# A change to a kernel

A Trainium2 kernel in Tile. Each change is traced through the code before it is run; then its result is given, and at the end why.

## The inputs

From the reference program:

~~~python
D_MODEL = 1024
BATCH = 1
SEQ = 1024
DEPTH = 2
GRID_W = 64
CTX_LEN = 256
N_MIXERS = 2
EPS = 1e-6
RET_HEADS = 4
RET_DK = 256
RET_DV = 512
RET_QK = RET_HEADS * RET_DK
RET_V = RET_HEADS * RET_DV
RET_IN = 2 * RET_QK + 2 * RET_V
RET_CHUNK = 128
ROPE_BASE = 10000.0
LRU_WIDTH = 1280
LRU_BLOCKS = 10
LRU_BW = LRU_WIDTH // LRU_BLOCKS
CONV_W = 4
LRU_C = 8.0
N_RET = (DEPTH + 1) // 2
N_LRU = DEPTH // 2
kernel_name = "hybrid_retention_rglru_prefix_dit"
_drawn_inputs = setup_inputs
def setup_inputs(seed: int = 0) -> dict:
    key = jax.random.key(seed)
    ks = jax.random.split(key, 24)
    f32 = jnp.float32
    nrm = lambda k, shape, s: jax.random.normal(k, shape, f32) * s
    x = nrm(ks[0], (BATCH, SEQ, D_MODEL), 1.0)
    c = nrm(ks[1], (BATCH, D_MODEL), 1.0)
    ctx = nrm(ks[2], (BATCH, CTX_LEN, D_MODEL), 1.0)
    c_ctx = nrm(ks[3], (D_MODEL,), 1.0)
    mod_w = nrm(ks[4], (DEPTH, D_MODEL, 3 * D_MODEL), D_MODEL ** -0.5)
    mod_b = nrm(ks[5], (DEPTH, 3 * D_MODEL), 0.02)
    norm_pre = 1.0 + nrm(ks[6], (DEPTH, D_MODEL), 0.02)
    norm_post = 1.0 + nrm(ks[7], (DEPTH, D_MODEL), 0.02)
    ret_w_in = nrm(ks[8], (N_RET, D_MODEL, RET_IN), D_MODEL ** -0.5)
    base = jnp.log1p(-(2.0 ** (-5.0 - jnp.arange(RET_HEADS, dtype=f32))))
    ret_log_decay = base * (1.0 + nrm(ks[9], (N_RET, 2, RET_HEADS), 0.1))
    ret_gn = 1.0 + nrm(ks[10], (N_RET, RET_V), 0.02)
    ret_w_out = nrm(ks[11], (N_RET, RET_V, D_MODEL), RET_V ** -0.5)
    lru_w_in = nrm(ks[12], (N_LRU, D_MODEL, 2 * LRU_WIDTH), D_MODEL ** -0.5)
    lru_conv_w = nrm(ks[13], (N_LRU, CONV_W, LRU_WIDTH), CONV_W ** -0.5)
    lru_conv_b = nrm(ks[14], (N_LRU, LRU_WIDTH), 0.01)
    lru_w_a = nrm(ks[15], (N_LRU, 2, LRU_BLOCKS, LRU_BW, LRU_BW), LRU_BW ** -0.5)
    lru_b_a = nrm(ks[16], (N_LRU, 2, LRU_WIDTH), 0.01)
    lru_w_x = nrm(ks[17], (N_LRU, 2, LRU_BLOCKS, LRU_BW, LRU_BW), LRU_BW ** -0.5)
    lru_b_x = nrm(ks[18], (N_LRU, 2, LRU_WIDTH), 0.01)
    a_pow_c = jax.random.uniform(ks[19], (N_LRU, 2, LRU_WIDTH), f32, 0.9, 0.999)
    a_base = a_pow_c ** (1.0 / LRU_C)
    lru_lambda = jnp.log(a_base) - jnp.log1p(-a_base)
    lru_w_out = nrm(ks[20], (N_LRU, LRU_WIDTH, D_MODEL), LRU_WIDTH ** -0.5)
    return {"x": x, "c": c, "ctx": ctx, "c_ctx": c_ctx,
            "mod_w": mod_w, "mod_b": mod_b, "norm_pre": norm_pre, "norm_post": norm_post,
            "ret_w_in": ret_w_in, "ret_log_decay": ret_log_decay, "ret_gn": ret_gn, "ret_w_out": ret_w_out,
            "lru_w_in": lru_w_in, "lru_conv_w": lru_conv_w, "lru_conv_b": lru_conv_b,
            "lru_w_a": lru_w_a, "lru_b_a": lru_b_a, "lru_w_x": lru_w_x, "lru_b_x": lru_b_x,
            "lru_lambda": lru_lambda, "lru_w_out": lru_w_out}
def setup_inputs(seed=0):
    import zlib
    import numpy as np
    out = dict(_drawn_inputs(seed))
    spreads = {}
    factors = {'norm_pre': 2.705,
     'norm_post': 4.145,
     'ret_gn': 15.896,
     'lru_conv_b': 5.751,
     'lru_b_a': 64.0,
     'lru_b_x': 46.96}
    for name, (base, spread) in spreads.items():
        noise = np.random.default_rng([zlib.crc32(name.encode()), seed]).standard_normal(out[name].shape)
        drawn = base * np.exp(spread * noise) if base else spread * noise
        out[name] = __import__('jax').numpy.asarray(drawn.astype(out[name].dtype))
    for name, factor in factors.items():
        out[name] = (out[name] * factor).astype(out[name].dtype)
    return out
~~~

## The kernel

This version passes the check below. Parts that the changes do not touch are left out, as marked.

~~~python
from contextlib import ExitStack
import numpy as np
import concourse.bass as bass
import concourse.tile as tile
from concourse import mybir
from concourse._compat import with_exitstack
F = mybir.dt.float32
R = mybir.dt.float32r
BF = mybir.dt.bfloat16
AF = mybir.ActivationFunctionType
ALU = mybir.AluOpType
PSUM = bass.MemoryType.PSUM
DRAM = bass.MemoryType.DRAM
P = 128
D = 1024
KT = D // P
SEQ = 1024
# ... lines 18 to 23 left out
NB = 10
# ... lines 25 to 50 left out
def hybrid_kernel(ctx: ExitStack, tc: tile.TileContext, x, cx, cst, rope, par, ldec,
                  mod0, modw, wru, wro, wlx, wlg, wgt, wlo, out):
    nc = tc.nc
    V, A, G, T, S = nc.vector, nc.scalar, nc.gpsimd, nc.tensor, nc.sync
    def pool(name, stack=ctx, space=None, side="left"):
# ... lines 56 to 73 left out
    dog = dp.tile([P, 8, NB - 2, P], F, name="dog")
# ... lines 75 to 107 left out
        def at(self, i, g, k, n=1):
# ... lines 109 to 124 left out
    def w1_split(u, w, lo=0, hi=D, on=G, hi_on=A):
# ... lines 126 to 147 left out
    def pbank(name, bufs=6):
# ... lines 149 to 180 left out
    def modulated(xts, g, bank, alloc, on_y=None):
        for k in range(KT):
# ... lines 183 to 185 left out
            modulate(ps, y, g, k, on_y if on_y and k % 2 else V, V if k % 2 else G)
# ... lines 187 to 199 left out
    def mod_mul(acc, mw):
        for kt in range(KT):
            o, a = acc[:, kt % 2, :], act[:, kt, 0:1]
# ... lines 203 to 206 left out
        V.tensor_tensor(acc[:, 0, :], acc[:, 0, :], acc[:, 1, :], ALU.add)
    def mod_cols(ps, acc):
        for s_ in range(2):
            T.matmul(ps[:, 2 * s_:2 * s_ + 2], acc[:, 0, s_ * P:(s_ + 1) * P], ones[:, 0:2], start=True, stop=True)
# ... lines 211 to 220 left out
    def mod_step(k):
        accl[k] = sp_y().rearrange("p (a b) -> p a b", a=2)
        mod_mul(accl[k], mws.pop(k))
    def mod_close(k):
        ps = psa.tile([P, 512], F, tag=("kt", "md")[bool(k)], name="ps_c")
        mod_cols(ps, accl.pop(k))
        mod_done(k, ps[:, 0:1], ps[:, 2:3])
    def modulate0(k):
        t = xT[k // 4][:, k % 4, :]
        modulate(t, t, 0, k, A, V if k == 7 else G)
# ... lines 231 to 249 left out
    warm = psa.tile([P, 512], F, tag="md", name="warm")
    for i in range(WARM):
        if i == WARM // 2:
            ps0 = psa.tile([P, 512], F, tag="kt", name="ps_c")
            mod_cols(ps0, accl.pop(0))
# ... lines 255 to 283 left out
    split_a(4, on=V)
# ... lines 285 to 328 left out
    start_order.close()
# ... lines 330 to 335 left out
    def g_piece(pool_, h, u, g, w, tag, bufs, put=S.dma_start):
# ... lines 337 to 343 left out
    def finish_g(pool_, h, u, g, ps, tag, bufs, put=S.dma_start):
# ... lines 345 to 356 left out
    with ExitStack() as st:
        ep = None
        def mod_mul1(acc, mw, k, w):
            if k == 0:
                V.tensor_scalar(acc, mw, act[:, k, w:w + 1], None, ALU.mult)
            else:
                V.scalar_tensor_tensor(acc, mw, act[:, k, w:w + 1], acc, ALU.mult, ALU.add)
        def mod_vec(layer, kind, vecs):
            accs = [ep.tile([P, D], F, tag=f"acc{w}", name="acc") for w in vecs]
            for k in range(KT):
                mw = ep.tile([P, D], F, tag="mwl", name="mwl", bufs=2)
                S.dma_start(mw, modw[layer, k * P:(k + 1) * P, kind * D:(kind + 1) * D])
                for w, acc in zip(vecs, accs):
                    mod_mul1(acc, mw, k, w)
            return accs
        def mod_sum(layer, kind, vecs, accs, lo=0, n=D, then=None):
            m, k0 = n // P, lo // P
            ps = psa.tile([P, 512], F, tag="md", name="ps_m")
            ps = ps[:, 0:4 * m].rearrange("p (w b c) -> p w b c", w=2, c=2)
            for w, acc in enumerate(accs):
                for k in range(m):
                    T.matmul(ps[:, w, k], acc[:, k * P:(k + 1) * P], ones[:, 0:2], start=True, stop=True)
            if then:
                then(lambda: mod_cols_done(layer, kind, vecs, ps, m, k0))
            else:
                mod_cols_done(layer, kind, vecs, ps, m, k0)
# ... lines 383 to 394 left out
        def decays():
            ct = ep.tile([P, 3, 2 * C], F, name="ct")
            S.dma_start(ct, cst[:, C_RELF:C_POS].rearrange("p (a b) -> p a b", a=3))
            pos = ep.tile([P, 9], F, name="pos")
            S.dma_start(pos, cst[:, C_POS:C_END])
            lg = ep.tile([P, 2 * H], F, name="lg")
            S.dma_start(lg, ldec.partition_broadcast(P))
            V.scalar_tensor_tensor(lg, lg, -1.0, lg, ALU.mult, ALU.min)
            for h in range(H):
                lf, lb = lg[:, h:h + 1], lg[:, H + h:H + h + 1]
                m = ep.tile([P, 2 * C], F, tag="m", name="m", bufs=2)
# ... lines 406 to 408 left out
                G.tensor_tensor(m, m, ct[:, 2], ALU.add)
# ... lines 410 to 414 left out
        def rates():
            sm_ = ep.tile([P, 4, 2 * NB], F, name="spl")
# ... lines 417 to 443 left out
        def finish_kq(h, g, kq, pse):
# ... lines 445 to 457 left out
            G.tensor_tensor(o2[:, 0], r[0, 0], r[1, 1], ALU.subtract)
            G.tensor_tensor(o2[:, 1], r[1, 0], r[0, 1], ALU.add)
# ... lines 460 to 472 left out
        def v_stage(h, chunks, between=None):
            un = [w1_unit(h, 4 + u) for u in range(4)]
            for c in chunks:
# ... lines 476 to 478 left out
                ev = ep.tile([P, 2, DV], F, tag="ev", name="ev", bufs=2)
# ... lines 480 to 507 left out
        st0.close()
        ep = pool("evB", st, side="right")
        accs = [mod_vec(0, 0, (1,))]
        def next_mod():
            mod_sum(0, 0, (1,), accs.pop())
            accs.append(mod_vec(0, 1, (1,)))
# ... lines 514 to 516 left out
        def ep_s(dt=F, n=512):
            return ep.tile([P, n], dt, tag="sgu", name="y", bufs=3)
# ... lines 519 to 521 left out
        g_unit(ep, 0, 2, (0, 1))
        squares(xts, lambda: ep.tile([P, D], BF, tag="sgu", name="junk", bufs=3), rstd0[:, 8:10], range(2))
        norm_x(xts, rstd0[:, 8:10])
        mod_sum(0, 1, (1,), accs.pop())
        st.pop_all().close()
        evA_st.close()
        ep = pool("evS", st, side="right")
        def rr(name="rr", dt=F):
            return ep.tile([P, 512], dt, tag="rr", name=name, bufs=8)
        def cb(shape, dt=R, name="cb"):
            return ep.tile(shape, dt, tag="cb", name=name, bufs=6)
        raws_ = [0]
        def raw_w(h, u):
# ... lines 535 to 537 left out
            else:
                raw = ep.tile([P, D], F, tag="rw", name="raw", bufs=2)
            S.dma_start(raw, wru[h, u])
            return raw
        def store(n, dst, src):
            later(n, lambda: S.dma_start(dst, src))
        def unit_cb(h, u):
            raw, wh, wl = raw_w(h, u), cb([P, D]), cb([P, D])
            w1_split(u, (raw, wh, wl), on=(V, V, G)[u % 3])
# ... lines 547 to 560 left out
        def ctx_done(h, kind, u, ps, scale=1.0):
            o = rr("ctx").rearrange("p (a b) -> p a b", a=2)
# ... lines 563 to 565 left out
            else:
                A.activation(o, ps, AF.Copy, scale=scale)
                store(1, (dk if kind == "k" else dq)[h][0], o)
                if kind == "k":
                    later(4, lambda: keys(h, 0, (o[:, 0], o[:, 1])))
        waiting = []
        def later(n, fn):
            waiting.append([n, fn])
# ... lines 574 to 580 left out
        g_piece(ep, 0, 3, 0, w, "rr", 8)
        hT.alloc(2)
        modulated(xts, 2, pbank, rr)
        g_piece(ep, 0, 3, 1, w, "rr", 8)
# ... lines 585 to 588 left out
        for nm in ("T2", "T1", "T3", "T4"):
            prods[nm] = [big([P, 4, 512], R, nm) if nm == "T4" else
                         ep.tile([P, 4, 512], R, name=nm) if nm == "T3" and i else
                         wp.tile([P, 4, 512], R, tag="tw", name=nm, bufs=5) for i in range(2)]
        def sums(k):
# ... lines 594 to 597 left out
            G.tensor_tensor(y12, y22, y12, ALU.subtract)
            V.tensor_tensor(y22, y22, y11, ALU.subtract)
            G.tensor_tensor(y21, y21, y22, ALU.subtract)
            for nm, y, on in (("T2", y22, V), ("T1", y11, V), ("T3", y12, V), ("T4", y21, G)):
# ... lines 602 to 632 left out
        class Seven:
            ORDER = ("A11", "A12", "S2", "S1", "S3", "S4", "A22", "A21")
            LO = {"A11": 1, "A12": 1, "S2": 1, "S1": 1, "S3": 1, "S4": 1, "A22": 1, "A21": 1}
# ... lines 636 to 644 left out
            def prep(self, nm):
                on = (V, G)[self.LO[nm]]
                if self.v:
                    hi, lo = cb([P, D]), cb([P, D])
                else:
                    both = cb([P, 2, 512])
                    hi, lo = both[:, 0], both[:, 1]
                self.w[nm] = hi, lo
                for n in range(0, 512 * self.slots, 512):
                    a1, a2, b1, b2 = ([q[:, n:n + 512] for q in self.q] + [None] * 3)[:4]
                    src = {"A11": a1, "A12": a2, "A21": b1, "A22": b2}.get(nm)
                    if src is None:
                        if nm == "S4":
                            src = self.s2.pop(0)
                            V.tensor_tensor(src, a2, src, ALU.subtract)
                        else:
                            src = ep.tile([P, 512], F, tag="s", name="s", bufs=4)
                            if nm == "S3":
                                V.tensor_tensor(src, a1, b1, ALU.subtract)
                            else:
                                V.tensor_tensor(src, b1, b2, ALU.add)
                            if nm == "S2":
                                V.tensor_tensor(src, src, a1, ALU.subtract)
                                self.s2.append(src)
                    h_, l_ = hi[:, n:n + 512], lo[:, n:n + 512]
                    A.activation(h_, src, AF.Copy)
                    split_l(on, l_, src, h_)
            def banks(self, nm):
                return [pbank(nm) for _ in range(self.slots)]
            def mm(self, pss, nm, bt, first=True):
                w, x = self.w[nm], prods[bt]
                for b, ps in enumerate(pss):
                    for j in range(self.slots):
                        for k in range(4):
                            for i, (w_, x_) in enumerate(((0, 0), (0, 1), (1, 0))):
                                flags = dict(start=first and j == 0 and k == 0 and i == 0, stop=k == 3 and i == 2,
                                             skip_group_check=True)
                                if self.v:
                                    o = (2 * b + j) * P
                                    T.matmul(ps[:, j * C:(j + 1) * C], x[x_][:, k, o:o + P],
                                             w[w_][:, k * C:(k + 1) * C], **flags)
                                else:
                                    T.matmul(ps, w[w_][:, k * P:(k + 1) * P], x[x_][:, k, :], **flags)
            def ctx(self, e):
                ws = [self.w[nm] for nm in (("A11", "A12"), ("A21", "A22"))[e]]
                if self.v or e == 0:
                    self.px = pbank("ps_x").rearrange("p (a b) -> p a b", a=2)
                for j in range(self.slots):
                    for k in range(KT):
                        w, kk = ws[k // 4], k % 4
                        for i, (w_, x_) in enumerate(((0, 0), (0, 1), (1, 0))):
                            flags = dict(start=k == 0 and i == 0, stop=k == KT - 1 and i == 2)
                            if self.v:
                                T.matmul(self.px[:, j], hT.seg(x_, 2, k, j * P, P), w[w_][:, kk * C:(kk + 1) * C],
                                         **flags)
                            else:
                                T.matmul(self.px[:, e], w[w_][:, kk * P:(kk + 1) * P], hT.at(x_, 2, k)[:, 0, :],
                                         **flags)
                if self.v:
                    o = rr("ev").rearrange("p (a b) -> p a b", a=2)
                    A.activation(o, self.px, AF.Copy)
                    store(1, dv[self.h][0][:, :, e * C:(e + 1) * C], o)
                elif e:
                    ctx_done(self.h, self.kind, self.u - 8 if self.kind == "g" else self.u, self.px, self.scale)
            def keep(self, pss):
                out = []
                for ps in pss:
                    out.append(rr("keep"))
                    A.activation(out[-1], ps, AF.Copy, scale=self.scale)
                return out
            def plus(self, pss, kept):
                for ps, t in zip(pss, kept):
                    if self.scale == 1.0:
                        V.tensor_tensor(t, ps, t, ALU.add)
                    else:
                        V.scalar_tensor_tensor(t, ps, self.scale, t, ALU.mult, ALU.add)
                return kept
            def use(self, nm):
                if nm == "A11":
                    self.pa = self.banks("pa")
                    self.mm(self.pa, nm, "B11")
                    self.r1 = self.keep(self.pa)
                elif nm == "A12":
# ... lines 728 to 734 stand in the diff
                elif nm == "S1":
# ... lines 736 to 741 stand in the diff
                elif nm == "S4":
                    self.mm(self.pc, nm, "B22", False)
                    self.done(0, 1, self.plus(self.pc, self.u2))
                elif nm == "A22":
                    self.mm(self.pa, nm, "T4", False)
                    self.done(1, 0, self.pa)
                else:
                    self.ctx(1)
            def done(self, i, g, ts):
                h, raw = self.h, (i, g) == (1, 0)
                if self.kind == "v":
                    for b, t in enumerate(ts):
                        if raw:
                            t, ps = rr("ev"), t
                            A.activation(t, ps, AF.Copy)
                        store(1, dv[h][1 + 2 * g + b][:, :, i * C:(i + 1) * C], t.rearrange("p (a b) -> p a b", a=2))
                elif self.kind == "g":
                    o = rr("sgu") if raw else ts[0]
                    A.activation(o, ts[0], AF.Silu)
                    for j in range(2):
                        store(1, dg[h][1 + 2 * g + j][:, self.u - 8 + i, :], o[:, j * C:(j + 1) * C])
                else:
                    self.c[i, g] = ts[0]
                    if (0, g) in self.c and (1, g) in self.c:
                        self.rotate(g, self.c[0, g], self.c[1, g])
            def rotate(self, g, ce, co):
                dst = (dk if self.kind == "k" else dq)[self.h]
                cos, sin = (cs[:, t, g * 512:(g + 1) * 512] for t in range(2))
                t0, t1 = rr("rot"), rr("rot")
                c2 = co if g else rr("rot")
                s = 1.0 if g else self.scale
                V.tensor_tensor(t0, ce, cos, ALU.mult)
                V.scalar_tensor_tensor(t1, co, s, sin, ALU.mult, ALU.mult)
                V.tensor_tensor(ce, ce, sin, ALU.mult)
                V.scalar_tensor_tensor(c2, co, s, cos, ALU.mult, ALU.mult)
                G.tensor_tensor(t0, t0, t1, ALU.subtract)
                G.tensor_tensor(ce, ce, c2, ALU.add)
                for j in range(2):
                    for e, o in enumerate((t0, ce)):
                        store(2, dst[1 + 2 * g + j][:, e, :], o[:, j * C:(j + 1) * C])
                if self.kind == "k":
                    for j in range(2):
                        later(5 + j, lambda j=j: keys(self.h, 1 + 2 * g + j, [o[:, j * C:(j + 1) * C] for o in (t0, ce)]))
        work = [Seven(h, kind, u) for h in range(1, H) for kind, u in
                (("k", 0), ("q", 2), ("v", 4), ("g", 8), ("g", 10))[:3 if h == H - 1 else 5]]
        steps = [(w, nm) for w in work for nm in Seven.ORDER]
        MP = 256
        mods = [(l, kind, vecs, lo, MP) for l, kind, vecs in ((0, 2, (0, 1)), (1, 0, (0, 1)), (1, 1, (0, 1)), (1, 2, (0,)))
                for lo in range(0, D, MP)]
        mod_steps = [(m, k) for m in mods for k in range(KT + 1)]
        mod_raw = {}
        accs = {}
        def mod_load(i):
            (l, kind, vecs, lo, n), k = mod_steps[i]
            if k < KT:
                mod_raw[i] = ep.tile([P, n], F, tag="mwl", name="mwl", bufs=3)
                A.dma_start(mod_raw[i], modw[l, k * P:(k + 1) * P, kind * D + lo:kind * D + lo + n])
# ... lines 799 to 814 stand in the diff
        seven_order.enter_context(tc.manual_schedule())
        made, room, raws_free = 0, 6, 4
        held = []
        loads = [(w, i) for w in work for i in range(4 if w.v else 2)]
        def load_raws():
            nonlocal raws_free
            while loads and raws_free:
                w, i = loads.pop(0)
                w.load(i)
                raws_free -= 1
        def preps():
            nonlocal made, room, raws_free
            while made < len(steps):
                nw, nn = steps[made]
                need = {"A11": 1, "A12": 2}.get(nn, 4) if nw.v else 4
                if nw.slots > room or len(nw.q) < need:
                    break
                nw.prep(nn)
                room -= nw.slots
                made += 1
                if nn == "A21":
                    raws_free += 4 if nw.v else 2
            load_raws()
        load_raws()
        preps()
        for si, (w, nm) in enumerate(steps):
            if made <= si:
                preps()
            w.use(nm)
            if si == len(steps) - 4:
                gate0 = w1_unit(3, 8)
            if si == len(steps) - 2:
                for i in range(2):
                    t = big([P, 4, 512], R, "hT10")
                    S.dma_start(t.bitcast(F), dh[i])
# ... lines 850 to 865 stand in the diff
                        mod_load(mod_i + 2)
            assert si + 1 < len(steps) or mod_i == len(mod_steps)
        while waiting:
            tick()
    epa_st.close()
    p3 = ExitStack()
    p2 = ExitStack()
    b2p = pool("big2", p3, side="right")
    ra = pool("retA", p2, side="right")
    def big2(shape, dt, name):
        return b2p.tile(shape, dt, tag="big2", name=name, bufs=2)
    def raw2(name, src):
        raw = ra.tile([P, 2, C], F, tag="raw2", name=name, bufs=3)
        S.dma_start(raw, src)
        return raw
    def raw4(name):
        return ra.tile([P, D], F, tag="raw4", name=name, bufs=2)
    def raw_v(h, c):
        raw = raw4("vraw").rearrange("p (a b) -> p a b", a=2)
        S.dma_start(raw, dv[h][c])
        return raw
    def load_v(h, c, raw=None, on=None):
        raw = raw_v(h, c) if raw is None else raw
        vh = ra.tile([P, 2, DV], R, tag="vh", name="vh", bufs=2)
        vl = ra.tile([P, 2, DV], R, tag="vl", name="vl", bufs=2)
        A.activation(vh, raw, AF.Copy)
        split_l(on or G, vl, raw, vh)
        return vh, vl
    def split_qk(pool_, raw, nm, bufs, on=None):
        qh = pool_.tile([P, 2, C], R, tag=nm + "h", name=nm + "h", bufs=bufs)
        ql = pool_.tile([P, 2, C], R, tag=nm + "l", name=nm + "l", bufs=bufs)
        A.activation(qh, raw, AF.Copy)
        split_l(on or G, ql, raw, qh)
        return qh, ql
    def load_q(h, c, raw=None, on=None):
        return split_qk(ra, raw2("qraw", dq[h][c]) if raw is None else raw, "q", 2, on)
    def load_kd(h, d, c, raw=None):
        if raw is None:
            raw = raw2("ktraw", dkt[h][c])
        kd = (ra if d else rc).tile([P, 2, 2, DK], R, tag="kd", name="kd")
        kh, kl = kd[:, 0], kd[:, 1]
        for tt in range(2):
            A.activation(kh[:, tt], raw[:, tt], AF.Copy, scale=kdec(h, d, tt))
            V.scalar_tensor_tensor(kl[:, tt], raw[:, tt], kdec(h, d, tt), kh[:, tt].bitcast(F),
                                   ALU.mult, ALU.subtract)
        return kh, kl
    opart, stB, stF, spB, spF = {}, {}, {}, {}, {}
    def state_half(bank, h, d, st_, e, kk, vv):
        ps = bank("g")
        n = 0
        for tt in range(2):
            for a, b in ((0, 0), (0, 1), (1, 0)):
                T.matmul(ps, kk[a][:, tt, e * P:(e + 1) * P], vv[b][:, tt, :], start=n == 0, stop=n == 5)
                n += 1
        if st_["new"]:
            V.tensor_copy(st_["t"][:, e, :], ps)
        else:
            V.scalar_tensor_tensor(st_["t"][:, e, :], st_["t"][:, e, :], cd[:, h, d:d + 1], ps, ALU.mult, ALU.add)
    def state_of(table, h):
        if h not in table:
            table[h] = {"t": big2([P, 2, DV], F, "stB") if table is stB else rc.tile([P, 2, DV], F, name="stF"),
                        "new": True}
        else:
            table[h]["new"] = False
        return table[h]
    def state_both(d):
        both = big2([P, 2, 2, DV], R, "sB") if d else first_sf.pop() if first_sf else new_sf()
        return both[:, 0], both[:, 1]
    def new_sf():
        return rc.tile([P, 2, 2, DV], R, name="sF")
    first_sf = []
    def state_split(state, d):
        sh, sl = state_both(d)
        A.activation(sh, state, AF.Copy)
        split_l(V, sl, state, sh)
        return sh, sl
    def q_state(bank, qq, ss_, qt):
        ps = bank("qs")
        n = 0
        for e in range(2):
# ... lines 946 to 957 left out
    def back_step(bank, h, i):
        c = BC[i]
        if c:
            qq = bq.pop((h, i))
# ... lines 962 to 966 left out
        if c != 1:
            kk, vv = bkv.pop((h, i))
# ... lines 969 to 995 left out
    def fwd_load(h, c, raws=(None, None)):
# ... lines 997 to 1004 left out
        on = V if (h, c) == (0, 0) else G
# ... lines 1006 to 1030 left out
    psa_st.close()
    p1.close()
# ... lines 1033 to 1060 left out
    def out_proj(s, qt, later=False):
# ... lines 1062 to 1077 left out
        if later:
# ... lines 1079 to 1081 left out
    class Finish:
# ... lines 1083 to 1102 left out
        def gate(self):
# ... lines 1104 to 1106 left out
            G.tensor_tensor(self.y, self.y, self.xt, ALU.add)
        def store(self):
            if self.t >= 2:
                G.dma_start(dx1[self.t - 2], self.y)
# ... lines 1111 to 1115 left out
    def convert(c, xn, ks=range(0, KT, 2), lo_on=(V, G), bank=bank_a, later=False):
# ... lines 1117 to 1141 left out
        if later:
# ... lines 1143 to 1178 left out
    def within(s, qt):
# ... lines 1180 to 1186 left out
        if s.c:
            op = opart.pop((s.h, s.c, qt))
# ... lines 1189 to 1258 left out
    seven_order.close()
    for si, (h, c) in enumerate(seq[1:-5], 1):
# ... lines 1261 to 1268 left out
        if si > 1:
# ... lines 1270 to 1294 left out
        cur = fwd_load(*seq[si + 1])
# ... lines 1296 to 1312 left out
    for c in range(5):
# ... lines 1314 to 1320 left out
        pieces = [lambda k=k: convert(c - 3, xnl[c - 3], (k,), (G, G)) for k in range(0, KT, 2)] if c > 2 else []
        def piece():
            if pieces:
                pieces.pop(0)()
# ... lines 1325 to 1423 left out
    p2l.close()
# ... lines 1425 to 1427 left out
    def unit(src, tag, w=D, bufs=3, dst=None, on=G, raw=None):
# ... lines 1429 to 1462 left out
    split = convert(2, xnl[2], bank=bank_m, later=True)
# ... lines 1464 to 1484 left out
    p2s.close()
# ... lines 1486 to 1503 left out
    split = convert(3, xnl[3], (4, 6), later=True)
# ... lines 1505 to 1512 left out
    last_order.close()
    p2.close()
# ... lines 1515 to 1519 left out
    def stage_x(b, done=(), both=None):
        xrp = xrps[b % 2]
        for g in (2, 0, 1):
            if g not in done:
                project_x(b, g)
        xc = wt("xc")
        def cw(j):
            return prm[:, V_CW + 4 * b + j:V_CW + 4 * b + j + 1]
        for o, i, n in ((SEQ, SEQ + GAP, CTX), (0, 0, SEQ)):
            V.tensor_scalar(xc[:, o:o + n], xrp[:, i + 2:i + 2 + n], cw(2), prm[:, V_CB + b:V_CB + b + 1],
                            ALU.mult, ALU.add)
            for j in (0, 1, 3):
                V.scalar_tensor_tensor(xc[:, o:o + n], xrp[:, i + j:i + j + n], cw(j), xc[:, o:o + n],
                                       ALU.mult, ALU.add)
        xh, xl = both or [lp.tile([P, NTOK], R, tag=f"xc{i}", name=f"xc{i}") for i in "hl"]
        def split():
            A.activation(xh, xc, AF.Copy)
            split_l(V, xl, xc, xh)
        if both:
            return xc, (xh, xl), split
        split()
        return xc, (xh, xl)
    def stage_g(b):
        w = unit(wlg[b], "wx") if b else wlg0
        gs = lp.tile([P, SEQ], F, tag="gs", name="gs", bufs=3)
        for g in range(2):
            ps = proj(w, g) if b or g else psg0[:, 0:512]
            o = gs[:, g * 512:(g + 1) * 512]
            A.activation(o, ps, AF.Sigmoid)
            V.tensor_tensor(o, ps, o, ALU.mult)
        return gs
    def gate(b, q, wg, xx, alloc=wt):
        pg = bank_g()
        for g in range(3):
            for i, (w_, x_) in enumerate(((0, 0), (0, 1), (1, 0))):
                T.matmul(pg[:, GO[g]:GO[g] + GN[g]], wg[w_][:, q * P:(q + 1) * P],
                         xx[x_][:, GO[g]:GO[g] + GN[g]], start=i == 0, stop=i == 2)
        d, isx = divmod(q, 2)
        bcol = (V_BX if isx else V_BA) + d * NB + b
        s = alloc(f"gate{q}")
        A.activation(s, pg[:, 0:NTOK], AF.Sigmoid, bias=prm[:, bcol:bcol + 1])
        return s
    def decay(b, gates, allocs=(wt, wt), between=None):
        ats = []
        for d in range(2):
            r = gates[2 * d]
            at = allocs[d]("a")
            col = d * NB + b
            A.activation(at, r, AF.Exp, scale=spc[:, 1, col:col + 1])
            A.activation(r, r, AF.Tanh, scale=spc[:, 0, col:col + 1])
            ats.append(at)
            if d == 0 and between:
                between()
        return ats
    def weigh(d, ats, gates):
        r, qd = gates[2 * d], wt("qd")
        G.tensor_tensor(qd, ats[d], ats[d], ALU.mult)
        V.scalar_tensor_tensor(r, qd, 1.0, r, ALU.add, ALU.mult)
    def stage_r1(b, xc, xx):
        wg = wgs.pop(b)
        gates = [gate(b, q, wg, xx) for q in range(4)]
        ats = decay(b, gates)
        for d in range(2):
            weigh(d, ats, gates)
            G.tensor_tensor(gates[2 * d + 1], gates[2 * d + 1], xc, ALU.mult)
        return ats, gates
    def stage_r2(b, ats, gates, gs, on=G):
        for d in range(2):
            A.activation(gates[2 * d], gates[2 * d], AF.Sqrt)
        hs = []
        for d in range(2):
            at, qd, hh = ats[d], gates[2 * d], gates[2 * d + 1]
            V.tensor_tensor(qd, qd, hh, ALU.mult)
            def dr(a, lo, hi):
                return a[:, lo:hi][:, ::-1] if d else a[:, lo:hi]
            V.tensor_tensor_scan(dr(hh, SEQ, NTOK), dr(at, SEQ, NTOK), dr(qd, SEQ, NTOK), 0.0, ALU.mult, ALU.add)
            last = hh[:, SEQ:SEQ + 1] if d else hh[:, NTOK - 1:NTOK]
            V.tensor_tensor_scan(dr(hh, 0, SEQ), dr(at, 0, SEQ), dr(qd, 0, SEQ), last, ALU.mult, ALU.add)
            hs.append(hh)
        hsum = hs[0][:, 0:SEQ]
# ... lines 1600 to 1606 stand in the diff
    load_wg(0)
    for b in range(NB - 1):
        x_[b] = stage_x(b, (2, 0) if b < 2 else ())
        if b >= 2:
            stage_r2(b - 2, *r_.pop(b - 2), g_[b - 2])
            store_g(b - 2, g_.pop(b - 2))
        g_[b] = stage_g(b)
        if b:
            r_[b - 1] = stage_r1(b - 1, *x_.pop(b - 1))
            load_wg(b)
    wl_ = {}
    def raw_op():
        return op_.tile([P, D], F, tag="raw", name="raw", bufs=2)
    def load_wl(k, hi=A, lo=V, raw=None):
        w = big([P, 2, D], R, "wl")
        raw = raw_op() if raw is None else raw
        S.dma_start(raw, wlo[k * P:(k + 1) * P, :])
        wl_[k] = w
        return lambda: split_wl(w, raw, hi, lo)
    def split_wl(w, raw, hi, lo):
        if hi is A:
            A.activation(w[:, 0, :], raw, AF.Copy)
        else:
            hi.tensor_copy(w[:, 0, :], raw)
        split_l(lo, w[:, 1, :], raw, w[:, 0, :])
    ogs = {}
    def load_og(t, lo=V):
        n = NB - 2
        both = big2([P, 2, n, P], R, "ogA")
        og = op_.tile([P, n, P], F, tag="ograw", name="og")
        S.dma_start(og, dog[:, t])
        A.activation(both[:, 0], og, AF.Copy)
        split_l(lo, both[:, 1], og, both[:, 0])
        for k in range(n):
            ogs[t, k] = both[:, 0, k, :], both[:, 1, k, :]
    def split_g(b, gs):
        both = [op_.tile([P, SEQ], R, tag="og89", name="og89", bufs=4) for _ in range(2)]
        A.activation(both[0], gs, AF.Copy)
        split_l(V, both[1], gs, both[0])
        for t in range(8):
            ogs[t, b] = tuple(o[:, t * P:(t + 1) * P] for o in both)
    def mm4(py, t, k, ns=range(2)):
        for i, (o_, w_) in enumerate(((0, 0), (0, 1), (1, 0))):
            for n in ns:
                T.matmul(py[n], ogs[t, k][o_], wl_[k][:, w_, n * 512:(n + 1) * 512],
                         start=k == 0 and i == 0, stop=k == NB - 1 and i == 2)
    fp = None
    def finish(t, py, step=D):
        xr = fp.tile([P, D], F, tag="xr", name="xr", bufs=2)
        S.dma_start(xr, dx1[t])
        ss = fp.tile([P, 2], F, tag="ss", name="ss", bufs=2)
        z = fp.tile([P, D], F, tag="z", name="z", bufs=2)
        for n in range(2):
            junk = fp.tile([P, 512], BF, tag="junk", name="junk", bufs=2)
            A.activation(junk, py[n], AF.Square, accum_out=ss[:, n:n + 1])
            V.tensor_tensor(z[:, n * 512:(n + 1) * 512], py[n], gn1[:, n * 512:(n + 1) * 512], ALU.mult)
        V.tensor_tensor(ss[:, 0:1], ss[:, 0:1], ss[:, 1:2], ALU.add)
        rms_rstd(ss[:, 0:1])
        for lo in range(0, D, step):
            hi = lo + step
            V.scalar_tensor_tensor(z[:, lo:hi], z[:, lo:hi], ss[:, 0:1], xr[:, lo:hi], ALU.mult, ALU.add)
            S.dma_start(out[0, t * P:(t + 1) * P, lo:hi], z[:, lo:hi])
    def bank_p():
        py = py4.tile([P, 2, 512], F, tag="py", name="py", bufs=3)
        return [py[:, n, :] for n in range(2)]
    xw9 = [big([P, NTOK + 4 * P], R, "xw9") for _ in range(2)]
    xc9, xx9, split9 = stage_x(NB - 1, (), [t[:, :NTOK] for t in xw9])
    stage_r2(NB - 3, *r_.pop(NB - 3), g_[NB - 3])
    store_g(NB - 3, g_.pop(NB - 3))
    gs9 = stage_g(NB - 1)
    tail = ExitStack()
    tail.enter_context(tc.manual_schedule())
    py_st = ExitStack()
    wg, (xc8, xx) = wgs.pop(NB - 2), x_.pop(NB - 2)
    raws = [big([P, 2, D], F, "raws") for _ in range(2)]
    wst_b = [load_wl(0, A, V, raws[0][:, 0])]
    raw9 = wraws.tile([P, 4 * P], F, tag="raw", name="raw", bufs=2)
    S.dma_start(raw9, wgt[NB - 1])
    wst_b += [load_wl(k, V if k == 1 else A, V, raws[k // 2][:, k % 2]) for k in range(1, 4)]
    w9 = [t[:, NTOK:] for t in xw9]
# ... lines 1687 to 1691 left out
    G.tensor_tensor(gates8[1], gates8[1], xc8, ALU.mult)
# ... lines 1693 to 1695 left out
    G.tensor_tensor(gates8[3], gates8[3], xc8, ALU.mult)
    wst.close()
# ... lines 1698 to 1709 left out
    G.tensor_tensor(gates9[1], gates9[1], xc9, ALU.mult)
# ... lines 1711 to 1715 left out
    G.tensor_tensor(gates9[3], gates9[3], xc9, ALU.mult)
    for k in range(4, K1):
        wst_b[k]()
    px_st.close()
# ... lines 1720 to 1727 left out
    load_wl(K1, lo=G)()
# ... lines 1729 to 1731 left out
    for t in range(1, 4):
# ... lines 1733 to 1735 left out
        if t == 1:
            for d in range(2):
                weigh(d, ats9, gates9)
            load_og(3, G)
# ... lines 1740 to 1744 left out
    lst.close()
    for k in range(K1, NB):
        for t in range(4):
            mm4(pys[t], t, k)
    tail.close()
    fp = pool("fin", p3, side="right")
    gn1 = fp.tile([P, D], F, name="gn1")
    S.dma_start(gn1, dgn[2].rearrange("o d -> (o d)").partition_broadcast(P))
    for t in range(4):
        finish(t, pys[t])
    for t in range(4, 8):
        load_og(t)
        py = bank_p() if t in (5, 6) else [bank_a("py") for _ in range(2)]
        last = t == 7
        for ns in ((0,), (1,)) if last else (range(2),):
            for k in range(NB):
                mm4(py, t, k, ns)
        finish(t, py, 512 if last else D)
    py_st.close()
    pa_st.close()
    p3.close()
def _tables():
    cst = np.zeros((P, C_END), np.float32)
    cst[:, C_EYE:C_EYE + P] = np.eye(P)
    cst[:, C_ONE:C_ONE + P] = 1.0
    p = np.arange(P)
    i = np.arange(C)
    for a in range(2):
        rel = i[None, :] - (a * P + p)[:, None]
        cst[:, C_RELF + a * C:C_RELF + (a + 1) * C] = np.maximum(rel, 0)
        cst[:, C_RELB + a * C:C_RELB + (a + 1) * C] = np.maximum(-rel, 0)
        cst[:, C_EYE2 + a * C:C_EYE2 + (a + 1) * C] = rel == 0
        n = a * P + p
        cst[:, C_POS + a] = C - 1 - n
        cst[:, C_POS + 2 + a] = n + 1
        cst[:, C_POS + 4 + a] = n
        cst[:, C_POS + 6 + a] = C - n
    cst[:, C_POS + 8] = C
    grid_w = 64
    n_freq = DK // 4
    inv = np.float32(10000.0) ** (-np.arange(n_freq, dtype=np.float32) / np.float32(n_freq))
    row = np.repeat(np.arange(SEQ // grid_w, dtype=np.float32), grid_w)
    col = np.tile(np.arange(grid_w, dtype=np.float32), SEQ // grid_w)
    ang = np.concatenate([row[:, None] * inv, col[:, None] * inv], axis=-1).astype(np.float32)
    rope = np.stack([np.cos(ang.astype(np.float64)).T, np.sin(ang.astype(np.float64)).T], axis=1)
    return cst, np.ascontiguousarray(rope.astype(np.float32))
def _cols(v):
    return np.asarray(v).reshape(-1, P).T
def kernel(**inputs):
    import concourse.bacc as bacc
    from concourse.bass_utils import run_bass_kernel_spmd as run
    a = {k: np.asarray(v) for k, v in inputs.items()}
    cst, rope = _tables()
    mb = a["mod_b"].reshape(2, 3, D)
    par = np.concatenate([
        np.stack([_cols(a["c"][0]), _cols(a["c_ctx"])], axis=2).reshape(P, 2 * KT),
        _cols(a["norm_pre"]), _cols(mb[:, 0]), _cols(mb[:, 1]), _cols(mb[:, 2]), _cols(a["norm_post"]), _cols(a["ret_gn"][0]),
        a["lru_conv_w"][0].reshape(4, NB, P).transpose(2, 1, 0).reshape(P, 4 * NB),
        _cols(a["lru_conv_b"][0]), _cols(a["lru_b_a"][0]), _cols(a["lru_b_x"][0]), _cols(a["lru_lambda"][0]),
    ], axis=1)
    w = a["ret_w_in"][0].reshape(KT, P, -1)
    units = []
    for h in range(H):
        for off in (H * DK, 0):
            cols = w[:, :, off + h * DK:off + (h + 1) * DK]
            units += [cols[:, :, e::2].transpose(1, 0, 2).reshape(P, D) for e in range(2)]
        off = 2 * H * DK + h * DV
        cols = w[:, :, off:off + DV]
        if h == 0:
            units += list(cols.reshape(4, 2, P, DV).transpose(0, 2, 1, 3).reshape(4, P, D))
        else:
            units += list(cols.reshape(2, 4, P, 2, C).transpose(3, 0, 2, 1, 4).reshape(4, P, D))
        off += H * DV
        units += [w[:, :, off + u * P:off + (u + 1) * P].transpose(1, 0, 2).reshape(P, D) for u in range(4)]
    wru = np.stack(units).reshape(H, 12, P, D)
    mod0 = a["mod_w"][0][:, :2 * D].reshape(KT, P, 2, KT, P).transpose(3, 1, 0, 2, 4).reshape(KT, P, KT, 2 * P)
    wl = a["lru_w_in"][0].reshape(KT, P, 2, NB, P).transpose(2, 3, 1, 0, 4).reshape(2, NB, P, D)
    wa, wx = a["lru_w_a"][0], a["lru_w_x"][0]
    wgt = np.stack([wa[0], wx[0], wa[1], wx[1]], axis=2).reshape(NB, P, 4 * P)
    arrays = {
        "x": a["x"][0], "ctx": a["ctx"][0], "cst": cst, "rope": rope, "par": par,
# ... lines 1826 to 1832 stand in the diff
        ins[f"in_{name}"] = v
        args.append(nc.dram_tensor(f"in_{name}", v.shape, mybir.dt.from_np(v.dtype), kind="ExternalInput").ap())
    args.append(nc.dram_tensor("out_0", (1, SEQ, D), F, kind="ExternalOutput").ap())
    with tile.TileContext(nc) as tc:
        hybrid_kernel(tc, *args)
    r = run(nc, [ins], core_ids=[0])
    return r.results[0]["out_0"]
~~~

## The check

Each version is built for the chip and then run in the instruction-level simulator with its race detector on. The run must end, and the outputs must be finite and agree with the reference within bounds. A version can fail by a data race, a semaphore race, a deadlock, NaN or inf, wrong values, a read of memory that it has not written, or a refusal by the build. The simulator fills memory that was never written with NaN and refuses most reads of bytes that still belong to an earlier tile. Tile gives a tile its slot at its first write; tiles of one tag take their slots in the order in which the code first writes them, while other ready work may be reordered; a deadlock over slots is found when the kernel is built.

## Change 1, to the kernel above

~~~diff
--- before.py
+++ after.py
@@ -728,7 +728,8 @@
                     pb = self.banks("pb")
                     self.mm(pb, nm, "B21")
                     self.done(0, 0, self.plus(pb, self.r1))
-                    self.ctx(0)
+                    if self.v:
+                        self.ctx(0)
                 elif nm == "S2":
                     self.mm(self.pa, nm, "T2", False)
                     self.u2 = self.keep(self.pa)
@@ -736,6 +737,8 @@
                     self.pc = self.banks("pc")
                     self.mm(self.pc, nm, "T1")
                     self.r5 = self.keep(self.pc)
+                    if not self.v:
+                        self.ctx(0)
                 elif nm == "S3":
                     self.mm(self.pa, nm, "T3", False)
                     self.done(1, 1, self.plus(self.pa, self.r5))
@@ -799,16 +802,17 @@
         def mod_do(i):
             m, k = mod_steps[i]
             if k == KT:
-                a_ = accs.pop(m)
-                mod_sum(*m[:3], a_, *m[3:], lambda fn: later(2, fn))
+                def close():
+                    mod_sum(*m[:3], accs.pop(m), *m[3:], lambda fn: later(2, fn))
+                later(MGAP, close)
                 return
             if k == 0:
-                accs[m] = [ep.tile([P, m[4]], F, tag=f"acc{w}", name="acc", bufs=1) for w in m[2]]
+                accs[m] = [ep.tile([P, m[4]], F, tag=f"acc{w}", name="acc", bufs=2) for w in m[2]]
             mw = mod_raw.pop(i)
             for w, acc in zip(m[2], accs[m]):
                 mod_mul1(acc, mw, k, w)
-        mod_i = mod_at = 0
-        MGAP = 1
+        mod_i = 0
+        MGAP = 4
         for i in range(3):
             mod_load(i)
         seven_order = ExitStack()
@@ -850,16 +854,13 @@
                     hT.t[1, 0, i] = t
                 gate1 = w1_load(3, 9)
             held.append(w.slots)
-            if nm not in ("A11", "A22"):
+            if nm not in ("A11", "A22") and (w.v or nm not in ("A12", "S2")):
                 room += sum(held)
                 held = []
             preps()
             tick()
             for i in range({"v": 3, "g": 2}.get(w.kind, int(nm in ("A11", "A12", "S2", "S1", "A21")))):
-                if mod_i < len(mod_steps):
-                    if mod_steps[mod_i][1] == KT and si < mod_at + MGAP:
-                        break
-                    mod_at = si
+                if mod_i < len(mod_steps) and (mod_steps[mod_i][1] or len(accs) < 2):
                     mod_do(mod_i)
                     mod_i += 1
                     if mod_i + 2 < len(mod_steps):
@@ -1600,7 +1601,8 @@
         V.tensor_tensor(hsum, hsum, hs[1][:, 0:SEQ], ALU.add)
         on.tensor_tensor(gs, gs, hsum, ALU.mult)
     def store_g(b, gs):
-        G.dma_start(dog[:, :, b, :], gs.rearrange("p (t c) -> p t c", c=P))
+        for t in (0, 4):
+            G.dma_start(dog[:, t:t + 4, b, :], gs[:, t * P:(t + 4) * P].rearrange("p (t c) -> p t c", c=P))
     x_, r_, g_, wgs = {}, {}, {}, {}
     def load_wg(b, on=G):
         wgs[b] = unit(wgt[b], "wg", 4 * P, 1, lp, on)
@@ -1826,7 +1828,7 @@
         "ldec": a["ret_log_decay"][0].reshape(-1), "mod0": mod0, "modw": a["mod_w"], "wru": wru, "wro": a["ret_w_out"][0],
         "wlx": wl[0], "wlg": wl[1], "wgt": wgt, "wlo": a["lru_w_out"][0],
     }
-    nc = bacc.Bacc("TRN2", target_bir_lowering=False, num_devices=1)
+    nc = bacc.Bacc("TRN2", target_bir_lowering=False, num_devices=1, dynamic_dma_scratch_size=8192)
     ins, args = {}, []
     for name, v in arrays.items():
         v = np.ascontiguousarray(v)
~~~

### Trace

1. Hunks in order.
 - `use("A12")`: `self.ctx(0)` now runs only for `v` work.
 - `use("S1")`: non-`v` work calls `self.ctx(0)` here. This touches bank `ps_x` and weights A11 and A12 in `cb`.
 - `mod_do`: the closing `mod_sum` goes through `later(4, close)`, and `acc0`/`acc1` go from 1 to 2 bufs.
 - `mod_at` goes, and `MGAP` becomes 4.
 - `held`: non-`v` work does not give room back at A12 or S2.
 - The mod loop has a new gate, `mod_steps[mod_i][1] or len(accs) < 2`.
 - `store_g`: two DMAs of four `t` blocks replace one of eight.
 - `Bacc` gets `dynamic_dma_scratch_size=8192`.

2. Are A11 and A12 still in their `cb` slots when `ctx(0)` reads them at S1? Non-`v` work takes one `cb` tile per prep from 6, with `room` starting at 6. First work: six preps (A11, A12, S2, S1, S3, S4) leave room 0. Uses A11, A12 and S2 append 1, 1, 1 to `held` with no release. S1 calls `w.use` first, which emits `ctx(0)`, then appends the fourth 1, and `room += sum(held)` gives 4. Only then does `preps()` write A22, A21 and the next work's A11 and A12. The reads precede the overwrites in the text, and Tile orders the pair.

3. Can the longer hold starve a prep? S1 must be prepared while A11, A12 and S2 are held: 4 of 6 slots, and preps go in order.
 - q to v: after S1 room 4 takes A22, A21 and v's A11 (2 slots). S3 and S4 return 2 for v's A12. A21 returns 2 for v's S2. v's A12 then returns 4.
 - v to g: v's A22 is held (2), A21 is prepared (2), and g's A11 and A12 take 2, which is 6. v's A21 returns 4, enough for g's S2, S1, S3 and S4.
 - Raws: A21's prep still returns 2 or 4 to `raws_free`, in the same prep order.
 So every `w.use(nm)` has its `self.w[nm]`. The `s` ring sees the same prep sequence as before.

4. PSUM. Non-`v` work has `pa` from A11 to A22, `pb` inside A12, `pc` from S1 to S4, and `ps_x` now from S1 to A21. At S1 that is three banks of 6. `ctx` with e=0 still creates `self.px` before `ctx(1)` writes `self.px[:, 1]`. Its `start` clears bits, not data, over the bank (the Trainium skill's page on PSUM), and group 0 had its last matmul at S1, so its sum stands. `pc`'s open group is in another bank, so no start in `px` reaches it. `ctx_done` still reads at A21, so the `rr` order for contexts is unchanged. `hT.t[1, 0, i]` is replaced only at `len(steps) - 2`, in the last v work, whose `ctx` reads segment 2.

5. Does `assert ... mod_i == len(mod_steps)` hold? There are 16 mods × 9 = 144 units. Mod m may start once mod m-2 is popped, four ticks after its KT unit. Steps: h=1 is si 0-39, h=2 is 40-79, h=3 is 80-103.
 - k, q: 5 units each, so 10 by si 15. KT(0) is at si 11 and closes at 15.
 - v 16-23: KT(1) at 18, and mod 2 starts at 18. KT(2) is at 21. Mod 3 wants to start at 21 but mod 1 closes at 22, so one unit is lost. The block ends with unit 32.
 - g 24-39: KT(3) at 25, and mod 4 starts at 25 because mod 2 closed in that tick. No loss; 65 units are done.
 - h=2: 75 after q. v: KT(8) at 57, KT(9) at 60, KT(10) at 63, with starts at 58, 61 and 64, and mod 8 closes at 61, mod 9 at 64. No loss; 99 after v, 131 after g.
 - h=3: 141 after k and q; the last three run at si 96.
 Seven spare steps remain, each worth 3 units, so a tick counted one later does not break it.

6. Accumulator life. Two mods at most are in `accs`, and `close` pops one as it emits its matmuls. Mod m+2's first write to `acc{w}` therefore follows mod m's readers in the text, and two bufs suffice. `close` captures `m` as a local of its own `mod_do` call, so late binding is no issue. `mod_raw` is untouched: three `mwl` tiles, at most one load per unit.

7. Bank `md`: `ps_m` now lives from `close` until the callback two ticks later. KT spacing is at least 3 steps (57, 60, 63), so closes are at least 3 ticks apart and the callback comes first. `close` now calls `later` from inside `tick`, whose body is left out. Whether it tolerates an append during its walk cannot be read here. The last close falls near si 100, and `while waiting: tick()` drains the remainder before the pools close.

8. `store_g`: for t=0 the destination is `dog[:, 0:4, b, :]`, shape [128, 4, 128], from `gs[:, 0:512]` viewed the same. For t=4 it is columns 512 to 1024. The eight blocks are covered once, and b stays at most 7, within `NB - 2`. Tile orders each `load_og(t)` after the half that holds its block. The source is SBUF with partition in dim 0.

9. Scratch. The Trainium skill's debugging page warns that too many descriptors for the Pool queue's carveout can hang. The old store has 128 × 8 = 1024 runs; at 16 bytes each that is 16384, the default carveout figure. The new halves have 512 runs, 8192 bytes, the same ratio to the new size. The other printed Pool DMA, `G.dma_start(dx1[...], self.y)`, has rows of D floats, 128 runs. Any Pool DMA in left-out lines, such as a `put` argument, cannot be checked. The exact rule for one transfer against this size is not stated by the Trainium skill.

10. Space: the accumulators grow by 2 × 1024 bytes a partition. A smaller carveout gives up to 8192 back. The total cannot be formed, but it does not rise.

11. Weighing. No certain fault appears. The riskiest new access is the S1 read of A11 and A12, closed by the `held` condition that excludes A12 and S2 for non-`v` work. What remains is the halved Pool descriptor scratch and the unseen `tick`; both would show as a hang or refusal. The forecast is a pass.

Verdict before the run: it passes the check (chance of passing: 85 in 100).

### Result

The version passed the check.

## Why change 1 passed

A near version deadlocked:

~~~text
DeadlockException: Deadlock detected!
Tile ps_m_4995 (needed by I-4996, InstMatmult from kernel.py::378) is waiting for a slot of tag 'md' of pool 'ps1' (bufs=1); all of that tag's slots are held by ps_m_4852.
Tile acc_4947 (needed by I-4949, InstTensorScalarPtr from kernel.py::361) is waiting for a slot of tag 'acc0' of pool 'evS' (bufs=2); all of that tag's slots are held by acc_4504, acc_4724.
Tile mwl_4951 (needed by I-4952, InstDMACopy from kernel.py::801) is waiting for a slot of tag 'mwl' (without tag= or offset=, a tile's tag is its name) of pool 'evS' (bufs=3); all of that tag's slots are held by mwl_4867, mwl_4943, mwl_4945.
[cut]
~~~

From that version to this one:

~~~diff
--- before.py
+++ after.py
@@ -803,6 +803,7 @@
             m, k = mod_steps[i]
             if k == KT:
-                a_ = accs.pop(m)
-                later(MGAP, lambda: mod_sum(*m[:3], a_, *m[3:], lambda fn: later(2, fn)))
+                def close():
+                    mod_sum(*m[:3], accs.pop(m), *m[3:], lambda fn: later(2, fn))
+                later(MGAP, close)
                 return
             if k == 0:
@@ -812,5 +813,5 @@
                 mod_mul1(acc, mw, k, w)
         mod_i = 0
-        MGAP = 5
+        MGAP = 4
         for i in range(3):
             mod_load(i)
@@ -860,5 +861,5 @@
             tick()
             for i in range({"v": 3, "g": 2}.get(w.kind, int(nm in ("A11", "A12", "S2", "S1", "A21")))):
-                if mod_i < len(mod_steps):
+                if mod_i < len(mod_steps) and (mod_steps[mod_i][1] or len(accs) < 2):
                     mod_do(mod_i)
                     mod_i += 1
~~~

The place most easily broken is the third accumulator of a tag. `acc` has `bufs=2`, and `later(MGAP, close)` emits the matmuls that read it four ticks after its KT unit. In a `v` block three units run per step, so the next KT unit comes three steps later and the mod after it wants its first write in that same step (si 21) or in the step after it (si 61 and 64). Ungated, the write at si 21 would stand in the text before the readers that free its slot.

The gate `mod_steps[mod_i][1] or len(accs) < 2` stops it. It works because `accs.pop(m)` moved inside `close`: `accs` now counts tiles whose readers are not yet emitted.

The near version popped at the KT unit, had no gate and delayed the readers by five ticks, which puts them behind such a write in either case. Its message shows the result: `acc_4947` waits for `acc0`, whose two slots are `acc_4504` and `acc_4724`. `ps_m_4995`, at the later `I-4996`, waits for `md`, held by `ps_m_4852`. Likely that bank's reader is queued on the Vector engine behind `I-4949`, and `I-4996` or a matmul after it reads one of the held accumulators; the cut message names neither reader. `mwl_4951` is blocked in the same knot.

The safe rule, inferred from the message: under `manual_schedule`, let a ring's next first write follow in the text the last readers of the slot it reuses. A write placed earlier deadlocks when those readers in turn wait for work queued behind it.

The trace in hindsight. The forecast was right. Steps 5 and 6 decided it: at si 21 mod 1 closes only at 22, so the gate costs one unit; 65, 131 and 144 units recount, and a close pops as it emits its matmuls. Step 7's spacing of three ticks also recounts. Steps 7, 9 and 10 rested on left-out lines: the body of `tick`, other Pool DMAs, the space total. The pass settles that `tick` tolerates the append and that build and simulator accept the 8192 scratch; the chip side of the scratch size is not run.

To carry over. When the readers of a ring tile are emitted by a delayed callback under a manual schedule, check that the counter gating the next allocation drops only where those readers are emitted, and count the fastest block's trips against the delay and `bufs`.
